# A change to a kernel

A Trainium2 kernel in raw Bass. Each change is traced through the code before it is run; then its result is given, and at the end why.

## The inputs

From the reference program:

~~~python
D_MODEL = 1024
BATCH = 1
SEQ = 256
DEPTH = 2
CHUNK = 64
N_MIXERS = 2
N_CONV_LAYERS = (DEPTH + 1) // 2
N_MLA_LAYERS = DEPTH // 2
CONV_WIDTH = 31
MLA_HEADS = 8
MLA_NOPE = 128
MLA_ROPE = 64
MLA_V = 128
MLA_Q_RANK = 384
MLA_KV_RANK = 256
ROPE_THETA = 10000.0
Q_BLOCK = 128
PEER_HEADS = 8
PEER_N_KEYS = 128
PEER_N_EXPERTS = PEER_N_KEYS * PEER_N_KEYS
PEER_D_QUERY = 256
PEER_TOPK = 16
PEER_TOKEN_BLOCK = 128
LN_EPS = 1e-5
RMS_EPS = 1e-6
DEEPNORM_ALPHA = (2 * DEPTH) ** 0.25
DEEPNORM_BETA = (8 * DEPTH) ** -0.25
kernel_name = 'hybrid_conv_mla_peer_deepnorm'
_drawn_inputs = setup_inputs
def setup_inputs(seed: int = 0) -> dict:
    key = jax.random.key(seed)
    ks = jax.random.split(key, 32)
    f32 = jnp.float32
    D, L, Lc, Lm = D_MODEL, DEPTH, N_CONV_LAYERS, N_MLA_LAYERS
    nrm = lambda k, shape, s: jax.random.normal(k, shape, f32) * s
    gain = lambda k, shape: 1.0 + 0.02 * jax.random.normal(k, shape, f32)
    x = jax.random.normal(ks[0], (BATCH, SEQ, D), f32)
    offsets = jax.random.randint(ks[1], (BATCH, 1), 0, 4096, dtype=jnp.int32)
    positions = offsets + jnp.arange(SEQ, dtype=jnp.int32)[None, :]
    return {
        'x': x,
        'positions': positions,
        'conv_w_in': nrm(ks[2], (Lc, D, 2 * D), D ** -0.5),
        'conv_b_in': nrm(ks[3], (Lc, 2 * D), 0.02),
        'conv_w_dw': nrm(ks[4], (Lc, CONV_WIDTH, D), CONV_WIDTH ** -0.5),
        'conv_b_dw': nrm(ks[5], (Lc, D), 0.02),
        'conv_ln_g': gain(ks[6], (Lc, D)),
        'conv_ln_b': nrm(ks[7], (Lc, D), 0.02),
        'conv_w_out': nrm(ks[8], (Lc, D, D), D ** -0.5 * DEEPNORM_BETA),
        'conv_b_out': nrm(ks[9], (Lc, D), 0.02),
        'mla_w_in': nrm(ks[10], (Lm, D, MLA_Q_RANK + MLA_KV_RANK + MLA_ROPE), D ** -0.5),
        'mla_q_norm': gain(ks[11], (Lm, MLA_Q_RANK)),
        'mla_kv_norm': gain(ks[12], (Lm, MLA_KV_RANK)),
        'mla_w_uq': nrm(ks[13], (Lm, MLA_Q_RANK, MLA_HEADS * (MLA_NOPE + MLA_ROPE)), MLA_Q_RANK ** -0.5),
        'mla_w_uk': nrm(ks[14], (Lm, MLA_KV_RANK, MLA_HEADS * MLA_NOPE), MLA_KV_RANK ** -0.5),
        'mla_w_uv': nrm(ks[15], (Lm, MLA_KV_RANK, MLA_HEADS * MLA_V), MLA_KV_RANK ** -0.5 * DEEPNORM_BETA),
        'mla_w_out': nrm(ks[16], (Lm, MLA_HEADS * MLA_V, D), (MLA_HEADS * MLA_V) ** -0.5 * DEEPNORM_BETA),
        'peer_w_q': nrm(ks[17], (L, D, PEER_HEADS * PEER_D_QUERY), D ** -0.5),
        'peer_sub_keys': nrm(ks[18], (L, 2, PEER_N_KEYS, PEER_D_QUERY // 2), (PEER_D_QUERY // 2) ** -0.5),
        'peer_u': nrm(ks[19], (L, PEER_N_EXPERTS, D), D ** -0.5),
        'peer_v': nrm(ks[20], (L, PEER_N_EXPERTS, D), DEEPNORM_BETA),
        'ln1_g': gain(ks[21], (L, D)),
        'ln1_b': nrm(ks[22], (L, D), 0.02),
        'ln2_g': gain(ks[23], (L, D)),
        'ln2_b': nrm(ks[24], (L, D), 0.02),
    }
def setup_inputs(seed=0):
    import zlib
    import numpy as np
    out = dict(_drawn_inputs(seed))
    spreads = {}
    factors = {'mla_q_norm': 8.0, 'mla_kv_norm': 8.0}
    for name, (base, spread) in spreads.items():
        noise = np.random.default_rng([zlib.crc32(name.encode()), seed]).standard_normal(out[name].shape)
        drawn = base * np.exp(spread * noise) if base else spread * noise
        out[name] = __import__('jax').numpy.asarray(drawn.astype(out[name].dtype))
    for name, factor in factors.items():
        out[name] = (out[name] * factor).astype(out[name].dtype)
    return out
~~~

## The kernel

This version passes the check below. Parts that the changes do not touch are left out, as marked.

~~~python
from contextlib import ExitStack
import concourse.bass as bass
from concourse import mybir
F32 = mybir.dt.float32
F32R = mybir.dt.float32r
F16 = mybir.dt.float16
I32 = mybir.dt.int32
U32 = mybir.dt.uint32
ACT = mybir.ActivationFunctionType
ALU = mybir.AluOpType
AX = mybir.AxisListType
P = 128
D = 1024
T = 256
HALVES = T // P
KD = D // P
DEPTH = 2
ALPHA = float((2 * DEPTH) ** 0.25)
LN_EPS = 1e-5
RMS_EPS = 1e-6
TAPS = 31
PAD = TAPS - 1
ROW = PAD + T + 2
PE_CHUNKS = (2, 3, 4)
# ... lines 25 to 28 left out
KQ, KKV = Q_RANK // P, KV_RANK // P
CHUNK = 64
SCALE = float((NOPE + ROPE) ** -0.5)
MASKED = -1e30
PH = 8
NKEYS = 128
TOPK = 16
HP = 2 * PH
# ... lines 37 to 44 stand in the diff
GATE_SCALE = 2.0 ** 15
assert EARLY + PER_BATCH * BATCHES <= NKEYS
DIAGONALS = 2
STREAM = [("conv_in", 2 * KD), ("conv_out", KD), ("wq0", HP), ("u0", NKEYS), ("v0", NKEYS),
          ("mla_in", KQ + KKV + 2), ("mla_out", KD), ("wq1", HP), ("u1", NKEYS), ("v1", NKEYS)]
FIRST, BLOCKS = {}, {}
_g = 0
for _name, _n in STREAM:
    FIRST[_name], BLOCKS[_name] = _g, _n
    _g += _n
PROJECTED = {"conv_in": 0, "wq0": 2 * KD, "u0": 2 * KD + HP, "mla_in": 2 * KD + HP + NKEYS}
PROJECTED["wq1"] = PROJECTED["mla_in"] + BLOCKS["mla_in"]
PROJECTED["u1"] = PROJECTED["wq1"] + HP
PARTS = 2
PART = KD // PARTS
SPLITS_BEFORE = [PARTS + KD + HALVES * PARTS * _n for _n in range(2 * DEPTH - 1)]
C_BIN, C_BDW, C_LNG, C_LNB, C_TAPS = 0, 2 * KD, 3 * KD, 4 * KD, 5 * KD
# ... lines 62 to 67 left out
def gated_tokens(n):
    return min(T, BATCH * ((n - EARLY) // PER_BATCH + 1))
def program(nc, x_rows, x_cols, positions, conv_par, mla_par, ln_par, keys, w_uq, w_uk, w_uv,
            blocks, out):
    with ExitStack() as ctx:
        def sb(name, shape, dtype=F32):
            return ctx.enter_context(nc.sbuf_tensor(name, shape, dtype))
        def sem(name):
            return ctx.enter_context(nc.semaphore(name))
        big = sb("big", [P, NKEYS, T])
        raw = sb("raw", [P, RING, D])
        high = sb("high", [P, RING, D], F32R)
        low = sb("low", [P, RING, D], F32R)
        xT_high = sb("xT_high", [P, KD, T], F32R)
        xT_low = sb("xT_low", [P, KD, T], F32R)
        x = sb("x", [P, HALVES, D])
        aux = sb("aux", [P, 3 * D])
# ... lines 85 to 93 stand in the diff
        y = ctx.enter_context(nc.psum_tensor("y", [P, 4, 512], F32))
        def room(slot, width, dtype=None):
            flat = big[:].rearrange("p b t -> p (b t)")[:, slot * T:slot * T + width]
            return flat if dtype is None else flat.bitcast(dtype)
        xT_in = room(0, KD * T).rearrange("p (k t) -> p k t", k=KD)
# ... lines 99 to 102 left out
        conv = room(24, KD * T).rearrange("p (k t) -> p k t", k=KD)
        squares = room(32, KD * T).rearrange("p (k t) -> p k t", k=KD)
        diagonals = room(60, len(PE_CHUNKS) * TAPS * P).rearrange("p (c w n) -> p c w n", w=TAPS, n=P)
        mean_c, var_c, std_c, rstd_c = (room(40 + n, T) for n in range(4))
        keysT = room(73, 2 * NKEYS).rearrange("p (s n) -> p s n", s=2)
# ... lines 108 to 125 stand in the diff
        lat_sq = room(7, (KQ + KKV) * T).rearrange("p (k t) -> p k t", t=T)
        pos_i = room(12, T, I32)
        angle, turns, turns_hi, turns_lo = (room(13 + n, T) for n in range(4))
        spare = room(17, T)
        cosT, sinT = room(18, T), room(19, T)
# ... lines 131 to 151 left out
        emptied = sem("emptied")
        xT_in_ok = [sem(f"xT_input_in_{part}") for part in range(PARTS)]
# ... lines 154 to 188 left out
        expo_ok = sem("gates_exponentiated")
        chosen_ok = sem("experts_chosen")
        chosen_mm = sem("chosen_transposed")
        late_ok = sem("late_hidden_made")
        xT_free = sem("xT_slots_free")
# ... lines 194 to 199 stand in the diff
        rms_std = sem("rms_std")
        lat_ok = sem("latent_normalised")
        ang_ok = sem("angles_made")
        trig_ok = sem("sines_made")
        small_mm = sem("small_projection")
# ... lines 205 to 212 left out
        att_t = sem("attention_transposed")
        att_c = sem("attention_probsT")
        att_o = sem("attention_out")
        att_h = sem("attention_out_high")
        att_l = sem("attention_out_low")
# ... lines 218 to 223 stand in the diff
        def _(sp):
            def load(name, c):
                slot = c % RING
                src = blocks[name[:-1] if name[-1] in "01" else name]
                if name[-1] in "01":
                    src = src[int(name[-1])]
                sp.dma_start(raw[:, slot, :], src[c - FIRST[name]]).then_inc(landed[slot], 16)
            for part in range(PARTS):
                ks = slice(PART * part, PART * (part + 1))
                sp.dma_start(xT_in[:, ks, :], x_cols[:, ks, :]).then_inc(xT_in_ok[part], 16)
                if part == 0:
# ... lines 235 to 238 left out
            for name, _ in STREAM:
                for c in range(max(FIRST[name], RING), end_of[name]):
# ... lines 241 to 247 left out
        def make_low(eng, ops, c):
            slot = c % RING
            eng.wait_ge(high_made, c + 1)
            ops.tensor_tensor(low[:, slot, :], raw[:, slot, :], high[:, slot, :].bitcast(F32),
                              ALU.subtract).then_inc(low_made[slot], 1)
        @block.gpsimd
        def _(pool):
            def low_stage(a, b):
                for c in range(a, b):
                    make_low(pool, nc.gpsimd, c)
            nc.gpsimd.iota(iota[:], [[1, P]], base=0, channel_multiplier=0,
# ... lines 259 to 261 left out
            nc.gpsimd.memset(padded[:, :, 0:PAD], 0.0).then_inc(consts, 1)
            pool.wait_ge(pool_fill, 1)
            nc.gpsimd.affine_select(out=ident[:], in_=ident[:], compare_op=ALU.not_equal, fill=1.0,
                                    base=0, pattern=[[-1, P]], channel_multiplier=1).then_inc(consts, 1)
            low_stage(0, FIRST["conv_out"] + RING)
# ... lines 267 to 276 stand in the diff
                    nc.gpsimd.memset(room(108, 4 * 2 * T), 0.0).then_inc(consts, 1)
                    pool.wait_ge(pool_fill, 2)
                    nc.gpsimd.memset(mask[0:CHUNK, CHUNK:P], MASKED).then_inc(consts, 1)
                    nc.gpsimd.memset(mask[0:CHUNK, 3 * P - CHUNK:3 * P], MASKED).then_inc(consts, 1)
                    low_stage(FIRST["mla_out"], end_of["mla_out"])
        @block.tensor
        def _(pe):
            def wait_low(c):
                pe.wait_ge(low_made[c % RING], c // RING + 1)
            def project_block(name, c, splits=None, release=False):
                first = FIRST[name]
# ... lines 288 to 295 left out
                for k in range(KD):
                    if splits is not None and k % PART == 0:
                        wait_xT(splits + k // PART)
                    cols = slice(k * P, (k + 1) * P)
                    for n, (w, m) in enumerate(((high, xT_high), (high, xT_low), (low, xT_high))):
                        mm = nc.tensor.matmul(work[:, bank, 0:T], w[:, s, cols], m[:, k, :],
                                              start=(k == 0 and n == 0),
                                              stop=(k == KD - 1 and n == 2))
                    if release and k == RING - 1:
                        mm.then_inc(xT_free, 1)
                mm.then_inc(block_used, 1)
# ... lines 307 to 314 left out
            def combine_block(a_slot, s, start, stop, halves=range(HALVES)):
                for h in halves:
                    rows = slice(h * P, (h + 1) * P)
                    for n, (a, v) in enumerate(((xT_high, high), (xT_high, low), (xT_low, high))):
                        for m in range(2):
                            mm = nc.tensor.matmul(y[:, 2 * h + m, :], a[:, a_slot, rows],
                                                  v[:, s, m * 512:(m + 1) * 512],
                                                  start=(start and n == 0), stop=(stop and n == 2))
                if HALVES - 1 in halves:
                    mm.then_inc(block_used, 1)
                return mm
            def combine_last(a_slots, g0, wait_block):
                for h in range(HALVES):
                    for n in range(RING):
                        if h == 0:
                            wait_block(g0 + n)
                        mm = combine_block(a_slots[n], (g0 + n) % RING, False, n == RING - 1, (h,))
                    if h == 0:
                        mm.then_inc(y_half, 1)
            def combine_all(name, wait_chunk):
                last = end_of[name] - RING
                def wait_block(g):
                    wait_low(g)
                    wait_chunk(g - FIRST[name])
# ... lines 339 to 341 left out
                combine_last(range(KD - RING, KD), last, wait_block)
            def column_sums(bank, col, src, chunks):
                for n, k in enumerate(chunks):
                    mm = nc.tensor.matmul(work[:, bank, col:col + T], ones[:], src[:, k, :],
                                          start=(n == 0), stop=(n == len(chunks) - 1))
                return mm
            def turn_x(n):
                for h in range(HALVES):
                    for k in range(KD):
# ... lines 351 to 354 left out
                        mm = nc.tensor.transpose(work[:, 2 * h + k // 4, (k % 4) * P:(k % 4 + 1) * P],
# ... lines 356 to 366 left out
            for c, k in enumerate(PE_CHUNKS):
                pe.wait_ge(glu_ok, k + 1)
                for w in range(TAPS):
                    pe.wait_ge(diag_ok, c * TAPS + w + 1)
                    mm = nc.tensor.matmul(y[:, c, 0:T], diagonals[:, c, w, :], padded[:, k, w:w + T],
# ... lines 372 to 375 left out
            for n, k in enumerate(order):
# ... lines 377 to 380 left out
                mm = chunk_sum(0, conv, k, n)
# ... lines 382 to 387 left out
            for layer in range(DEPTH):
                if layer == 1:
# ... lines 390 to 397 left out
                    for j in range(12 + HEADS):
# ... lines 399 to 406 left out
                        for k in range(chunks):
                            mm = nc.tensor.matmul(work[:, j % 4, 0:T], w[:, k, :], latent_n[:, k0 + k, :],
                                                  start=(k == 0), stop=(k == chunks - 1))
                        mm.then_inc(small_mm, 1)
                    def att_scores(h):
                        if h >= 2:
                            pe.wait_ge(att_m, h - 1)
                        for q in range(HALVES):
                            n = (q + 1) * P
                            cols = slice(q * P, q * P + n)
                            rows = slice(q * P, (q + 1) * P)
                            nc.tensor.matmul(work[:, h % 2, cols], queries[:, 4 + h, rows],
                                             keys_n[:, h, 0:n], start=True, stop=False)
                            for s in range(2):
                                mm = nc.tensor.matmul(work[:, h % 2, cols],
# ... lines 422 to 424 left out
                        mm.then_inc(att_s, 1)
                    def att_out(h):
# ... lines 427 to 429 left out
                        for q in range(3):
                            mm = nc.tensor.transpose(work[:, 2, q * P:(q + 1) * P],
                                                     probs[:, h % 2, q * P:(q + 1) * P], ident[:])
                        mm.then_inc(att_t, 1)
                    def att_mix(h):
# ... lines 435 to 440 left out
                        for q, key, start, stop in ((0, 0, True, True), (1, 0, True, False), (1, 1, False, True)):
                            mm = nc.tensor.matmul(work[:, 3, q * P:(q + 1) * P],
# ... lines 443 to 445 left out
                        mm.then_inc(att_o, 1)
# ... lines 447 to 450 left out
                    for h in range(HALVES):
                        for m in range(2):
                            for k in range(KKV):
                                mm = nc.tensor.matmul(y[:, 2 * h + m, :],
# ... lines 455 to 457 left out
                        mm.then_inc(value_mm, 1)
                    first, last = FIRST["mla_out"], end_of["mla_out"] - RING
# ... lines 460 to 473 left out
                    combine_last(range(KD - RING, KD), last, wait_head)
# ... lines 475 to 480 left out
                for h in range(HALVES):
                    for j in range(HP):
                        if j % 4 == 0 and h == 1:
                            pe.wait_ge(score_ok, 8 * layer + j // 4 + 1)
                        mm = nc.tensor.matmul(y[:, j // 4, (j % 4) * P:(j % 4 + 1) * P],
                                              queryT[:, j, h * P:(h + 1) * P], keysT[:, j % 2, :],
                                              start=True, stop=True)
                        if j % 4 == 3:
                            mm.then_inc(score_mm, 1)
                project(f"u{layer}", EARLY, skip=1)
                pe.wait_ge(chosen_ok, layer + 1)
                for q in range(3):
                    for h in range(HALVES):
                        n = 2 * q + h
                        mm = nc.tensor.transpose(y[:, n // 4, (n % 4) * P:(n % 4 + 1) * P],
                                                 chosen[:, q, h * P:(h + 1) * P], ident[:])
                mm.then_inc(chosen_mm, 1)
                def spread(b):
                    before = batches_before(layer)
# ... lines 500 to 511 stand in the diff
                for c in range(u0 + EARLY, u0 + NKEYS):
                    project_block(f"u{layer}", c, release=(c == u0 + NKEYS - 1))
                    b, odd = divmod(c - u0 - EARLY, PER_BATCH)
# ... lines 515 to 520 stand in the diff
                    wait_low(c)
                    pe.wait_ge(a_low, c + 1 - first + NKEYS * layer)
                    combine_block(c % RING, c % RING, c == first, False)
                for c in range(first, end_of[v] - RING):
                    gathered(c)
                last = end_of[v] - RING
                def wait_both(g):
                    wait_low(g)
                    pe.wait_ge(a_low, g + 1 - FIRST[v] + NKEYS * layer)
                combine_last([g % RING for g in range(last, last + RING)], last, wait_both)
# ... lines 531 to 533 left out
        def _(act):
            A = nc.scalar.activation
            def load_table(function, n):
                A(warm[:, n:n + 1], ones[:, 0:1], function)
            def make_high(c):
# ... lines 539 to 542 left out
                A(high[:, slot, :], raw[:, slot, :], ACT.Copy).then_inc(high_made, 1)
            def project(name, empty, first=0):
                g0 = FIRST[name]
# ... lines 546 to 549 left out
            def ln_rows(n, rows=None):
                for r in rows or range(LN_ROWS[n]):
                    act.dma_start(aux[:, r * D:(r + 1) * D],
                                  ln_par[n, r:r + 1, :].to_broadcast([P, D])).then_inc(ln_in[n], 16)
            def std(n, next_blocks=()):
                load_table(ACT.Sqrt, 0)
                for h in range(HALVES):
# ... lines 557 to 560 left out
                    A(stats[:, 30 + h:31 + h], stats[:, 28 + h:29 + h], ACT.Sqrt).then_inc(std_ok, 1)
            def split_xT(n):
                for h in range(HALVES):
                    for part in range(PARTS):
                        act.wait_ge(x_turned, PARTS * (HALVES * n + h) + part + 1)
                        A(xT_high[:, PART * part:PART * (part + 1), h * P:(h + 1) * P],
                          work[:, 2 * h + part, :].rearrange("p (k t) -> p k t", t=P),
                          ACT.Copy).then_inc(xT_hi_ok, 1)
            act.wait_ge(xT_in_ok[0], 16)
            for part in range(PARTS):
                if part > 0:
                    make_high(0)
                    act.wait_ge(xT_in_ok[part], 16)
                ks = slice(PART * part, PART * (part + 1))
                A(xT_high[:, ks, :], xT_in[:, ks, :], ACT.Copy).then_inc(xT_hi_ok, 1)
# ... lines 576 to 579 left out
            def diagonal(n):
                c, w = n // TAPS, n % TAPS
                at = C_TAPS + PE_CHUNKS[c] * TAPS + w
                A(diagonals[:, c, w, :], ident[:], ACT.Identity,
                  scale=conv_p[:, at:at + 1]).then_inc(diag_ok, 1)
            for t in range(2 * KD):
# ... lines 586 to 593 left out
                dst = value_gate if gate else value
# ... lines 595 to 613 left out
            for k in range(KD + 1):
                if k < KD:
                    act.wait_ge(norm_ok, k + 1)
                    A(squares[:, k, :], conv[:, k, :], ACT.Silu,
                      bias=conv_p[:, C_LNB + k:C_LNB + k + 1],
                      scale=conv_p[:, C_LNG + k:C_LNG + k + 1]).then_inc(silu_ok, 1)
# ... lines 620 to 624 left out
            for layer in range(DEPTH):
                if layer == 1:
# ... lines 627 to 634 left out
                    def empty(t, bank):
                        dst = latent[:, t, :] if t < KQ + KKV else k_rot[:, t - KQ - KKV, :]
                        A(dst, work[:, bank, 0:T], ACT.Copy).then_inc(emptied, 1)
                    g0 = FIRST["mla_in"]
                    for t in range(BLOCKS["mla_in"]):
                        if t == BLOCKS["mla_in"] - 1:
                            load_table(ACT.Sqrt, 0)
                            act.wait_ge(rms_var, 1)
                            A(rms[:], rms[:], ACT.Sqrt).then_inc(rms_std, 1)
                        act.wait_ge(block_used, g0 + t + 1)
                        empty(t, (g0 + t) % RING)
                        if t == KQ + KKV - 1:
                            act.wait_ge(emptied, PROJECTED["mla_in"] + t + 1)
                            A(lat_sq[:], latent[:], ACT.Square).then_inc(lat_sq_ok, 1)
# ... lines 649 to 655 left out
                    A(cosT, turns, ACT.Sin).then_inc(trig_ok, 1)
                    for j in range(12 + HEADS):
                        act.wait_ge(small_mm, j + 1)
                        dst = queries[:, j, :] if j < 12 else keys_n[:, j - 12, :]
                        A(dst, work[:, j % 4, 0:T], ACT.Copy).then_inc(small_ok, 1)
                    def exps(h):
                        act.wait_ge(att_m, h + 1)
                        for q in range(HALVES):
                            cols = slice(q * P, q * P + (q + 1) * P)
                            n = 4 * (h % 2) + q
                            mm = A(probs[:, h % 2, cols], probs[:, h % 2, cols], ACT.Exp,
                                   bias=att_st[:, n:n + 1], scale=SCALE,
                                   accum_out=att_st[:, 8 + n:9 + n])
                        mm.then_inc(att_e, 1)
                    def emptyo(h):
                        act.wait_ge(att_o, h + 1)
                        A(xT_high[:, h, :], work[:, 3, 0:T],
                          ACT.Copy).then_inc(att_h, 1)
# ... lines 674 to 676 left out
                    A(values[:, 1, :], y[:, 2:4, :].rearrange("p b n -> p (b n)"),
                      ACT.Copy).then_inc(value_ok[1], 1)
# ... lines 679 to 684 left out
                std(2 * layer, range(FIRST[f"wq{layer}"], FIRST[f"wq{layer}"] + RING))
                split_xT(2 * layer)
                project(f"wq{layer}", lambda t, bank: A(
                    queryT[:, t, :], work[:, bank, 0:T], ACT.Copy).then_inc(emptied, 1))
                u0 = FIRST[f"u{layer}"]
                act.wait_ge(block_used, u0 + 1)
                make_high(u0 + RING)
                for n in range(HALVES * HP // 4):
                    act.wait_ge(score_mm, 8 * layer + n + 1)
                    A(scores[:, 4 * n:4 * n + 4, :].rearrange("p j n -> p (j n)"), y[:, n % 4, :],
                      ACT.Copy).then_inc(score_ok, 1)
                def gelu(n):
                    bank = work[:, bank_of(n), 0:T]
                    if n < EARLY:
                        A(big[:, n, :], bank, ACT.Gelu).then_inc(emptied, 1)
                        return
                    here = gated_tokens(n)
                    if here < T:
                        A(big[:, n, here:T], bank[:, here:T], ACT.Gelu)
                    A(bank[:, 0:here], bank[:, 0:here], ACT.Gelu).then_inc(late_ok, 1)
# ... lines 705 to 707 left out
                for n in range(EARLY):
                    if n == EXP_AT:
                        act.wait_ge(expo_in, layer + 1)
                        A(cand_v, cand_v, ACT.Exp).then_inc(expo_ok, 1)
                    gelu(n)
                    if n + 1 < EARLY:
# ... lines 714 to 721 stand in the diff
                def a_hi(c):
                    A(xT_high[:, c % RING, :], big[:, c - v0, :], ACT.Copy).then_inc(a_high, 1)
                act.wait_ge(gated, batches_before(layer + 1))
                act.wait_ge(xT_free, layer + 1)
                for c in range(v0, v0 + RING):
                    a_hi(c)
                split_after(u0 + NKEYS - 1)
                gelu(NKEYS - 1)
                ln_rows(2 * layer + 1)
                act.wait_ge(emptied, PROJECTED[f"u{layer}"] + NKEYS)
# ... lines 732 to 735 left out
                std(2 * layer + 1, range(FIRST["mla_in"], FIRST["mla_in"] + RING)
                    if layer + 1 < DEPTH else ())
        @block.vector
        def _(dve):
            V = nc.vector
            count = [0]
            def step(ins):
                count[0] += 1
                ins.then_inc(v_step, 1)
                dve.wait_ge(v_step, count[0])
            def step_before(ins):
                count[0] += 1
                ins.then_inc(v_step, 1)
                if count[0] > 1:
                    dve.wait_ge(v_step, count[0] - 1)
            def low_stage(a, b):
                for c in range(a, b):
                    make_low(dve, V, c)
            def layer_norm(n, end, bias_in=False):
                dve.wait_ge(ln_in[n], 16 * LN_ROWS[n])
                for h in range(HALVES):
# ... lines 757 to 769 left out
                    V.tensor_scalar(stats[:, 28 + h:29 + h], stats[:, 25 + 2 * h:26 + 2 * h], LN_EPS,
                                    None, ALU.add).then_inc(var_ok, 1)
# ... lines 772 to 774 left out
                    step(V.reciprocal(stats[:, 32 + h:33 + h], stats[:, 30 + h:31 + h]))
                    parts = (1, PARTS)[h]
                    for part in range(parts):
                        cols = slice(part * D // parts, (part + 1) * D // parts)
                        V.scalar_tensor_tensor(xs[:, cols], xs[:, cols], stats[:, 32 + h:33 + h],
                                               aux[:, D:2 * D][:, cols], ALU.mult,
                                               ALU.add).then_inc(x_ready[h], 1)
            def split_xT(n):
                for h in range(HALVES):
                    for part in range(PARTS):
                        dve.wait_ge(xT_hi_ok, SPLITS_BEFORE[n] + PARTS * h + part + 1)
                        at = (slice(None), slice(PART * part, PART * (part + 1)), slice(h * P, (h + 1) * P))
                        V.tensor_tensor(xT_low[at],
                                        work[:, 2 * h + part, :].rearrange("p (k t) -> p k t", t=P),
                                        xT_high[at].bitcast(F32), ALU.subtract).then_inc(xT_lo_ok, 1)
            def select(layer):
                dve.wait_ge(score_ok, 8 * (layer + 1))
                def top16(lanes, values, indices):
                    best = [values[:, j * TOPK:(j + 1) * TOPK] for j, _, _ in lanes]
                    place = [indices[:, j * TOPK:(j + 1) * TOPK] for j, _, _ in lanes]
                    for (_, row, _), top in zip(lanes, best):
                        step_before(V.max(top[:, 0:8], row))
                    for (_, row, rest), top, at in zip(lanes, best, place):
                        V.max_index(at[:, 0:8], top[:, 0:8], row)
                        step_before(V.match_replace(rest, top[:, 0:8], row, LOWEST))
                    for (_, _, rest), top in zip(lanes, best):
                        step_before(V.max(top[:, 8:16], rest))
# ... lines 802 to 903 stand in the diff
                        make_low(dve, V, u0 + n + RING)
            def combine(layer):
                v0 = FIRST[f"v{layer}"]
                def a_lo(c):
                    dve.wait_ge(a_high, c - v0 + NKEYS * layer + 1)
                    V.tensor_tensor(xT_low[:, c % RING, :], big[:, c - v0, :],
                                    xT_high[:, c % RING, :].bitcast(F32),
                                    ALU.subtract).then_inc(a_low, 1)
                for c in range(v0, v0 + RING):
                    a_lo(c)
                make_low(dve, V, v0 + RING - 1)
                late(layer, NKEYS - 1)
                for c in range(v0 + RING, end_of[f"v{layer}"]):
                    a_lo(c)
                    make_low(dve, V, c)
            for part in range(PARTS):
                ks = slice(PART * part, PART * (part + 1))
                dve.wait_ge(xT_hi_ok, part + 1)
                V.tensor_tensor(xT_low[:, ks, :], xT_in[:, ks, :], xT_high[:, ks, :].bitcast(F32),
                                ALU.subtract).then_inc(xT_lo_ok, 1)
            dve.wait_ge(consts, 4)
            V.tensor_copy(iota16[:], iota[:])
            dve.wait_ge(conv_par_in, 16)
            tap = lambda k, w: conv_p[:, C_TAPS + k * TAPS + w:C_TAPS + k * TAPS + w + 1]
            def glu(k):
                dve.wait_ge(emptied, 2 * k + 2)
                V.tensor_tensor(padded[:, k, PAD:PAD + T], value[:, k, :], value_gate[:, k, :],
                                ALU.mult).then_inc(glu_ok, 1)
            for chunks in DVE_CHUNKS:
                for k in chunks:
                    glu(k)
                for w in range(TAPS):
# ... lines 936 to 938 left out
                    for k in chunks:
                        if w == TAPS - 1:
                            dve.wait_ge(v_step, count[0])
                        if w == 0:
                            dve.wait_ge(glu_ok, k + 1)
                            ins = V.tensor_scalar(conv[:, k, :], padded[:, k, 0:T], tap(k, 0),
                                                  conv_p[:, C_BDW + k:C_BDW + k + 1],
                                                  ALU.mult, ALU.add)
                        else:
                            ins = V.scalar_tensor_tensor(conv[:, k, :], padded[:, k, w:w + T],
# ... lines 949 to 952 left out
                        else:
                            ins.then_inc(conv_done, 1)
# ... lines 955 to 957 left out
            for k in range(KD):
                V.tensor_tensor(conv[:, k, :], conv[:, k, :], mean_c, ALU.subtract).then_inc(mean_ok, 1)
            dve.wait_ge(stat_mm, 2)
            V.tensor_scalar(var_c, work[:, 3, T:2 * T], 1.0 / D, LN_EPS, ALU.mult,
                            ALU.add).then_inc(cvar_ok, 1)
            dve.wait_ge(cstd_ok, 1)
            step(V.reciprocal(rstd_c, std_c))
            for k in range(KD + 2):
                if k < KD:
                    V.tensor_tensor(conv[:, k, :], conv[:, k, :], rstd_c, ALU.mult).then_inc(norm_ok, 1)
                if k >= 2:
                    dve.wait_ge(xT_hi_ok, PARTS + k - 1)
                    V.tensor_tensor(xT_low[:, k - 2, :], squares[:, k - 2, :],
                                    xT_high[:, k - 2, :].bitcast(F32),
                                    ALU.subtract).then_inc(xT_lo_ok, 1)
            dve.wait_ge(x_in, 16 * HALVES)
            dve.wait_ge(ln_in[0], 16 * LN_ROWS[0])
            for h in range(HALVES):
                last = V.scalar_tensor_tensor(x[:, h, :], x[:, h, :], ALPHA, aux[:, 2 * D:3 * D],
# ... lines 977 to 979 left out
            for layer in range(DEPTH):
                if layer == 1:
# ... lines 982 to 1005 left out
                    for part, ks in ((0, range(KQ)), (1, range(KQ, KQ + KKV))):
                        step(V.reciprocal(rms[:, part, :], rms[:, part, :]))
                        for k in ks:
                            last = V.scalar_tensor_tensor(latent_n[:, k, :], latent[:, k, :],
# ... lines 1010 to 1081 left out
    parts, rest = [6.28125], 2 * math.pi - 6.28125
    for _ in range(2):
        scale = 2.0 ** (10 - math.floor(math.log2(rest)))
# ... lines 1085 to 1088 left out
def kernel(x, positions, conv_w_in, conv_b_in, conv_w_dw, conv_b_dw, conv_ln_g, conv_ln_b,
# ... lines 1090 to 1135 left out
    ins = {
        "x_rows": xr.reshape(HALVES, P, D),
        "x_cols": xr.reshape(T, KD, P).transpose(2, 1, 0),
        "positions": arr["positions"].reshape(1, T),
        "conv_par": conv_par,
        "mla_par": mla_par,
# ... lines 1142 to 1153 left out
    ins = {k: np.ascontiguousarray(v) for k, v in ins.items()}
    nc = bacc.Bacc("TRN2", target_bir_lowering=False, num_devices=1)
    aps = {k: nc.dram_tensor(k, v.shape, mybir.dt.from_np(v.dtype), kind="ExternalInput").ap()
# ... lines 1157 to 1159 left out
    rest = [aps[k] for k in ins if k not in names]
# ... lines 1161 to 1163 left out
~~~

## The check

Each version is built for the chip and then run in the instruction-level simulator with its race detector on. The run must end, and the outputs must be finite and agree with the reference within bounds. A version can fail by a data race, a semaphore race, a deadlock, NaN or inf, wrong values, a read of memory that it has not written, or a refusal by the build. The simulator fills memory that was never written with NaN and refuses most reads of bytes that still belong to an earlier tile. The race detector takes semaphore waits and drains, with what follows from them, as order. Queue order serves between TensorE's matmuls and transposes, except in the row-tile case below; on another engine it does not order a compute instruction's write after an earlier compute instruction's read, whatever the distance. It also counts as data races, when nothing orders them, two engines on one PSUM bank and 32-partition quadrant, reads included; two matmuls from different row tiles of one tiling mode into one bank and quadrant; and two Pool instructions in which different Q7 cores both read or both write the same 16 partitions, the cores being counted from each operand's start partition. A wait on an engine's compute instruction covers its earlier compute instructions. Most reads of SBUF or PSUM bytes last written under another tensor's name are refused, padding included.

## Change 1, to the kernel above

~~~diff
--- before.py
+++ after.py
@@ -37,8 +37,11 @@
 LOWEST = -3.0e38
 RING = 3
 BANKS = 4
-EARLY = 56
-EXP_AT = 48
+EARLY = 40
+EXP_AT = 27
+PICK_LOWS = (25, 31)
+TALL, WIDE = 4, 4
+CANDS = TALL * TOPK + (TOPK - TALL) * WIDE
 BATCH = 8
 BATCHES = T // BATCH
 PER_BATCH = 2
@@ -85,9 +88,9 @@
         iota = sb("iota", [P, P])
         ident = sb("ident", [P, P])
         ones = sb("ones", [P, P])
-        chosenT = sb("chosenT", [P, 4, T])
+        index2 = sb("index2", [P, BATCHES, 2, BATCH, 2], F16)
+        gate2 = sb("gate2", [P, BATCHES, 2, BATCH, 2], F16)
         iota16 = sb("iota16", [P, P], F16)
-        gate16 = sb("gate16", [P, T], F16)
         warm = sb("warm", [P, 4])
         stats = sb("stats", [P, 64])
         work = ctx.enter_context(nc.psum_tensor("work", [P, 4, 512], F32))
@@ -108,18 +111,24 @@
         queryT = room(112, HP * T).rearrange("p (j t) -> p j t", j=HP)
         scores = room(96, HALVES * HP * NKEYS).rearrange("p (j n) -> p j n", n=NKEYS)
         top_v = room(80, HALVES * HP * TOPK)
-        top_i = room(82, HALVES * HP * TOPK)
         cand_v = room(84, HALVES * PH * TOPK)
         cand_i = room(85, HALVES * PH * TOPK, U32)
-        rank1_u, rank2_u = room(86, T, U32), room(87, T, U32)
-        rank1, rank2 = room(88, T), room(89, T)
+        in_wide, shift, keep = room(86, T, U32), room(87, T, U32), room(88, T, U32)
+        rank1_u, rank2_u = room(89, T, U32), room(93, T, U32)
         top_u = room(90, HALVES * HP * TOPK, U32)
-        row_a, row_b = [room(92, T), room(86, T)], [room(93, T), room(87, T)]
+        rest = [room(92, NKEYS), room(95, NKEYS)]
         gate_sum = room(94, HALVES * PH)
-        gate_inv = room(95, HALVES * PH)
-        match = room(96, PH * TOPK * TOPK)
-        picked = room(104, PH * TOPK * TOPK)
-        onehots = aux[:].bitcast(F16).rearrange("p (s q t n) -> p s q t n", s=2, q=3, n=NKEYS)
+        gate_inv = room(94, T)[:, P:P + HALVES * PH]
+        gate_scaled = room(90, T)
+        cands = room(112, HALVES * PH * CANDS).rearrange("p (j c) -> p j c", c=CANDS)
+        rank2 = room(119, 2 * T, F16).rearrange("p (s k d) -> p s k d", s=2, d=2)
+        ids16 = room(82, T, F16)
+        match = room(96, 16 * T, F16).rearrange("p (s k i) -> p s k i", s=2, i=TOPK)
+        picked = room(112, 16 * T, F16).rearrange("p (s k i) -> p s k i", s=2, i=TOPK)
+        by8 = room(96, 8 * T, F16).rearrange("p (s k i) -> p s k i", s=2, i=8)
+        by4 = room(104, 4 * T, F16).rearrange("p (s k i) -> p s k i", s=2, i=4)
+        by2 = room(108, 2 * T, F16).rearrange("p (s k i) -> p s k i", s=2, i=2)
+        onehots = aux[:].bitcast(F16).rearrange("p (s q n) -> p s q n", s=2, q=3)
         chosen = aux[:, 16 * P:16 * P + 3 * T].rearrange("p (q t) -> p q t", q=3)
         latent = room(0, (KQ + KKV) * T).rearrange("p (k t) -> p k t", t=T)
         k_rot = room(5, 2 * T).rearrange("p (s t) -> p s t", s=2)
@@ -194,6 +203,7 @@
         hots_ok = sem("onehots_made")
         spread_ok = sem("gates_spread")
         gated = sem("hidden_gated")
+        placed = sem("gates_placed")
         lat_sq_ok = sem("latent_squares")
         rms_mm = sem("rms_sums")
         rms_var = sem("rms_variance")
@@ -218,6 +228,10 @@
         out_ok = sem("output_stored")
         def batches_before(layer):
             return layer * BATCHES
+        def spread_gates(b):
+            q = b % 2
+            return y[:, 2 * q:2 * q + 2, :].rearrange("p u n -> p (u n)").rearrange(
+                "p (t e) -> p e t", e=NKEYS)
         end_of = {name: FIRST[name] + BLOCKS[name] for name in FIRST}
         block = ctx.enter_context(nc.Block())
         @block.sync
@@ -267,10 +281,8 @@
             for layer in range(DEPTH):
                 low_stage(FIRST[f"wq{layer}"], FIRST[f"wq{layer}"] + RING)
                 u0 = FIRST[f"u{layer}"]
-                low_stage(u0 + RING, u0 + EARLY + 4)
-                for b in range((NKEYS - EARLY - 4) // 2):
-                    pool.wait_ge(hots_ok, batches_before(layer) + min(b + 3, BATCHES))
-                    make_low(pool, nc.gpsimd, u0 + EARLY + 5 + 2 * b)
+                low_stage(u0 + RING, u0 + PICK_LOWS[0])
+                low_stage(u0 + PICK_LOWS[1], u0 + EARLY + 4)
                 if layer == 0:
                     low_stage(FIRST["mla_in"], end_of["mla_in"])
                     nc.gpsimd.memset(mask, 0.0).then_inc(pool_fill, 1)
@@ -500,12 +512,14 @@
                     pe.wait_ge(hots_ok, before + b + 1)
                     if b >= 2:
                         pe.wait_ge(gated, before + b - 1)
+                        pe.wait_ge(placed, before + b - 1)
                     q = b % 2
                     for t in range(BATCH):
                         cols = slice(t % 4 * NKEYS, (t % 4 + 1) * NKEYS)
                         for part in range(2):
-                            mm = nc.tensor.matmul(y[:, 2 * q + t // 4, cols], onehots[:, q, 0, t, :],
-                                                  onehots[:, q, 1 + part, t, :],
+                            token = slice(t * NKEYS, (t + 1) * NKEYS)
+                            mm = nc.tensor.matmul(y[:, 2 * q + t // 4, cols], onehots[:, q, 2, token],
+                                                  onehots[:, q, part, token],
                                                   start=(part == 0), stop=(part == 1))
                     mm.then_inc(spread_ok, 1)
                 u0 = FIRST[f"u{layer}"]
@@ -515,6 +529,7 @@
                     if odd and b < BATCHES:
                         spread(b)
                 pe.wait_ge(gated, batches_before(layer + 1))
+                pe.wait_ge(placed, batches_before(layer + 1))
                 v = f"v{layer}"
                 first = FIRST[v]
                 def gathered(c):
@@ -714,8 +729,16 @@
                         split_after(u0 + n + 1)
                 act.wait_ge(chosen_ok, layer + 1)
                 split_after(u0 + EARLY)
+                def place(b):
+                    done = EARLY + PER_BATCH * b
+                    act.wait_ge(spread_ok, batches_before(layer) + b + 1)
+                    A(big[:, done:, b * BATCH:(b + 1) * BATCH], spread_gates(b)[:, done:, :],
+                      ACT.Copy, scale=1.0 / GATE_SCALE).then_inc(placed, 1)
                 for n in range(EARLY, NKEYS - 1):
                     gelu(n)
+                    b, odd = divmod(n - EARLY, PER_BATCH)
+                    if odd and b < BATCHES:
+                        place(b)
                     if n + 1 < NKEYS - 1:
                         split_after(u0 + n + 1)
                 v0 = FIRST[f"v{layer}"]
@@ -802,102 +825,133 @@
                     for (_, _, rest), top, at in zip(lanes, best, place):
                         step_before(V.max_index(at[:, 8:16], top[:, 8:16], rest))
                 for j in range(0, HALVES * HP, 2):
-                    top16([(j + lane, scores[:, j + lane, :], row_b[lane][:, 0:NKEYS])
-                           for lane in range(2)], top_v, top_u)
+                    top16([(j + lane, scores[:, j + lane, :], rest[lane]) for lane in range(2)],
+                          top_v, top_u)
+                tv = top_v.rearrange("p (j s k) -> p j s k", s=2, k=TOPK)
+                rows = HALVES * PH
                 dve.wait_ge(v_step, count[0])
-                step_before(V.tensor_copy(top_i, top_u))
-                tv = top_v.rearrange("p (j s k) -> p j s k", s=2, k=TOPK)
-                for j in range(0, HALVES * PH, 2):
-                    for lane in range(2):
-                        step_before(V.tensor_tensor(
-                            row_a[lane].rearrange("p (a b) -> p a b", b=TOPK),
-                            tv[:, j + lane, 0, :].unsqueeze(2).to_broadcast([P, TOPK, TOPK]),
-                            tv[:, j + lane, 1, :].unsqueeze(1).to_broadcast([P, TOPK, TOPK]), ALU.add))
-                    top16([(j + lane, row_a[lane], row_b[lane]) for lane in range(2)], cand_v, cand_i)
+                for a, b, at, high_ in ((0, TALL, 0, TOPK), (TALL, TOPK, TALL * TOPK, WIDE)):
+                    shape = [P, rows, b - a, high_]
+                    V.tensor_tensor(
+                        cands[:, :, at:at + (b - a) * high_].rearrange("p j (a b) -> p j a b", b=high_),
+                        tv[:, :, 0, a:b].unsqueeze(3).to_broadcast(shape),
+                        tv[:, :, 1, 0:high_].unsqueeze(2).to_broadcast(shape), ALU.add)
+                step(V.tensor_copy(ids16, top_u))
+                for j in range(0, rows, 2):
+                    top16([(j + lane, cands[:, j + lane, :], rest[lane][:, 0:CANDS])
+                           for lane in range(2)], cand_v, cand_i)
                 dve.wait_ge(v_step, count[0])
                 cv = cand_v.rearrange("p (j k) -> p j k", k=TOPK)
-                shape = [P, HALVES * PH, TOPK]
-                step(V.tensor_copy(gate_inv, cv[:, :, 0]))
+                shape = [P, rows, TOPK]
+                V.tensor_copy(gate_inv, cv[:, :, 0])
+                step(V.tensor_scalar(in_wide, cand_i, 6, None, ALU.logical_shift_right))
                 V.tensor_tensor(cv, cv, gate_inv.unsqueeze(2).to_broadcast(shape),
                                 ALU.subtract).then_inc(expo_in, 1)
-                V.tensor_scalar(rank1_u, cand_i, 4, None, ALU.logical_shift_right)
-                step(V.tensor_scalar(rank2_u, cand_i, TOPK - 1, None, ALU.bitwise_and))
-                V.tensor_copy(rank1, rank1_u)
-                step(V.tensor_copy(rank2, rank2_u))
-                m4 = match.rearrange("p (h k i) -> p h k i", k=TOPK, i=TOPK)
-                p4 = picked.rearrange("p (h k i) -> p h k i", k=TOPK, i=TOPK)
-                full = [P, PH, TOPK, TOPK]
-                for h in range(HALVES):
-                    for side, rank in ((0, rank1), (1, rank2)):
-                        rk = rank[:, h * P:(h + 1) * P].rearrange("p (h k) -> p h k", k=TOPK)
-                        ids = top_i[:, h * HP * TOPK:(h + 1) * HP * TOPK].rearrange(
-                            "p (h s i) -> p h s i", s=2, i=TOPK)[:, :, side, :]
-                        step(V.tensor_tensor(match.rearrange("p (k i) -> p k i", i=TOPK),
-                                             rank[:, h * P:(h + 1) * P].unsqueeze(2)
-                                             .to_broadcast([P, P, TOPK]),
-                                             iota[:, 0:TOPK].unsqueeze(1).to_broadcast([P, P, TOPK]),
-                                             ALU.is_equal))
-                        step(V.tensor_tensor(p4, m4, ids.unsqueeze(2).to_broadcast(full), ALU.mult))
-                        step(V.tensor_reduce(chosen[:, side, h * P:(h + 1) * P],
-                                             picked.rearrange("p (k i) -> p k i", i=TOPK),
-                                             AX.X, ALU.add))
+                V.tensor_scalar(shift, in_wide, -2.0, 4.0, ALU.mult, ALU.add)
+                step(V.tensor_scalar(keep, in_wide, float(WIDE - TOPK), TOPK - 1.0,
+                                     ALU.mult, ALU.add))
+                V.tensor_tensor(rank1_u, cand_i, shift, ALU.logical_shift_right)
+                step(V.tensor_tensor(rank2_u, cand_i, keep, ALU.bitwise_and))
+                twice = [P, T, 2]
+                V.scalar_tensor_tensor(rank2[:, 0], in_wide.unsqueeze(2).to_broadcast(twice),
+                                       float(TALL - TALL * TOPK // WIDE),
+                                       rank1_u.unsqueeze(2).to_broadcast(twice), ALU.mult, ALU.add)
+                step(V.tensor_copy(rank2[:, 1], rank2_u.unsqueeze(2).to_broadcast(twice)))
+                lows = list(range(FIRST[f"u{layer}"] + PICK_LOWS[0], FIRST[f"u{layer}"] + PICK_LOWS[1]))
+                pairs = [P, T, TOPK // 2, 2]
+                halved = lambda ap: ap.rearrange("p k (i d) -> p k i d", d=2)
+                for side in range(2):
+                    step_before(V.tensor_tensor(
+                        halved(match[:, side]), rank2[:, side].unsqueeze(2).to_broadcast(pairs),
+                        halved(iota16[:, 0:TOPK].unsqueeze(1).to_broadcast([P, T, TOPK])), ALU.is_equal))
+                    make_low(dve, V, lows[side])
+                ids = ids16.rearrange("p (j s i) -> p j s i", s=2, i=TOPK)
+                full = [P, rows, TOPK, TOPK]
+                for side in range(2):
+                    step_before(V.tensor_tensor(
+                        picked[:, side].rearrange("p (j k) i -> p j k i", k=TOPK),
+                        match[:, side].rearrange("p (j k) i -> p j k i", k=TOPK),
+                        ids[:, :, side, :].unsqueeze(2).to_broadcast(full), ALU.mult))
+                    make_low(dve, V, lows[2 + side])
+                for n, (dst, src) in enumerate(((by8, picked), (by4, by8), (by2, by4))):
+                    wide = dst.shape[-1]
+                    for side in range(2):
+                        step_before(V.tensor_tensor(dst[:, side], src[:, side, :, 0:wide],
+                                                    src[:, side, :, wide:2 * wide], ALU.add))
+                    if n < 2:
+                        make_low(dve, V, lows[4 + n])
+                for side in range(2):
+                    step_before(V.tensor_tensor(chosen[:, side, :], by2[:, side, :, 0],
+                                                by2[:, side, :, 1], ALU.add))
                 dve.wait_ge(expo_ok, layer + 1)
                 step(V.tensor_reduce(gate_sum, cv, AX.X, ALU.add))
                 step(V.reciprocal(gate_inv, gate_sum))
                 V.tensor_tensor(chosen[:, 2, :].rearrange("p (j k) -> p j k", k=TOPK), cv,
                                 gate_inv.unsqueeze(2).to_broadcast(shape),
                                 ALU.mult).then_inc(chosen_ok, 1)
+            pairs = [P, 2 * BATCH, NKEYS // 2, 2]
+            def in_pairs(ap):
+                return ap.rearrange("p (t n d) -> p t n d", n=NKEYS // 2, d=2)
             def make_onehots(layer, b):
                 q, before = b % 2, batches_before(layer)
                 if b >= 2:
                     dve.wait_ge(spread_ok, before + b - 1)
-                for t in range(BATCH):
-                    i1, i2, g_high, g_low = (chosenT[:, n, b * BATCH + t:b * BATCH + t + 1]
-                                             for n in range(4))
-                    V.tensor_scalar(onehots[:, q, 0, t, :], iota16[:], i2, None, ALU.is_equal)
-                    V.tensor_scalar(onehots[:, q, 1, t, :], iota16[:], i1, g_high,
-                                    ALU.is_equal, ALU.mult)
-                    last = V.tensor_scalar(onehots[:, q, 2, t, :], iota16[:], i1, g_low,
-                                           ALU.is_equal, ALU.mult)
-                last.then_inc(hots_ok, 1)
+                each = iota16[:].unsqueeze(1).to_broadcast([P, 2 * BATCH, NKEYS])
+                step(V.tensor_tensor(
+                    in_pairs(onehots[:, q, 1:3].rearrange("p q n -> p (q n)")),
+                    each.rearrange("p t (n d) -> p t n d", d=2),
+                    index2[:, b].rearrange("p s t d -> p (s t) d").unsqueeze(2).to_broadcast(pairs),
+                    ALU.is_equal))
+            def scale_onehots(layer, b):
+                q = b % 2
+                for part in range(2):
+                    ins = V.tensor_tensor(
+                        in_pairs(onehots[:, q, part]), in_pairs(onehots[:, q, 1]),
+                        gate2[:, b, part].unsqueeze(2).to_broadcast([P, BATCH, NKEYS // 2, 2]),
+                        ALU.mult)
+                ins.then_inc(hots_ok, 1)
             def gate(layer, b):
-                q, before = b % 2, batches_before(layer)
+                before = batches_before(layer)
                 done = EARLY + PER_BATCH * b
-                dve.wait_ge(spread_ok, before + b + 1)
+                dve.wait_ge(placed, before + b + 1)
                 dve.wait_ge(emptied, PROJECTED[f"u{layer}"] + done)
-                gates = y[:, 2 * q:2 * q + 2, :].rearrange("p u n -> p (u n)").rearrange(
-                    "p (t e) -> p e t", e=NKEYS)
-                hid = big[:, :, b * BATCH:(b + 1) * BATCH]
-                V.tensor_scalar(hid[:, done:, :], gates[:, done:, :], 1.0 / GATE_SCALE, None, ALU.mult)
-                V.scalar_tensor_tensor(hid[:, 0:done, :], gates[:, 0:done, :], 1.0 / GATE_SCALE,
-                                       hid[:, 0:done, :], ALU.mult, ALU.mult).then_inc(gated, 1)
+                hid = big[:, 0:done, b * BATCH:(b + 1) * BATCH]
+                V.scalar_tensor_tensor(hid, spread_gates(b)[:, 0:done, :], 1.0 / GATE_SCALE, hid,
+                                       ALU.mult, ALU.mult).then_inc(gated, 1)
             def late(layer, n):
                 here = gated_tokens(n)
                 dve.wait_ge(late_ok, layer * (NKEYS - EARLY) + n - EARLY + 1)
-                dve.wait_ge(gated, batches_before(layer) + here // BATCH)
+                dve.wait_ge(placed, batches_before(layer) + here // BATCH)
                 V.tensor_tensor(big[:, n, 0:here], work[:, bank_of(n), 0:here], big[:, n, 0:here],
                                 ALU.mult).then_inc(emptied, 1)
             def gate_blocks(layer):
                 u0 = FIRST[f"u{layer}"]
                 dve.wait_ge(chosen_mm, layer + 1)
-                V.tensor_copy(chosenT[:, 0:2, :].rearrange("p q t -> p (q t)"), y[:, 0, :])
-                scaled = chosenT[:, 3, :]
-                step(V.tensor_scalar(scaled, y[:, 1, 0:T], GATE_SCALE, None, ALU.mult))
-                step(V.tensor_copy(gate16[:], scaled))
-                step(V.tensor_copy(chosenT[:, 2, :], gate16[:]))
-                step(V.tensor_tensor(scaled, scaled, chosenT[:, 2, :], ALU.subtract))
-                make_onehots(layer, 0)
-                make_onehots(layer, 1)
+                twice = [P, BATCHES, BATCH, 2]
+                def by_batch(ap):
+                    return ap.rearrange("p (b t) -> p b t", t=BATCH).unsqueeze(3).to_broadcast(twice)
+                step(V.tensor_scalar(gate_scaled, y[:, 1, 0:T], GATE_SCALE, None, ALU.mult))
+                V.tensor_copy(gate2[:, :, 1], by_batch(gate_scaled))
+                for s in range(2):
+                    step(V.tensor_copy(index2[:, :, s], by_batch(y[:, 0, s * T:(s + 1) * T])))
+                step(V.tensor_tensor(gate2[:, :, 0], by_batch(gate_scaled), gate2[:, :, 1],
+                                     ALU.subtract))
+                for b in range(2):
+                    make_onehots(layer, b)
+                    scale_onehots(layer, b)
                 for b in range(BATCHES):
                     n = EARLY + PER_BATCH * b
+                    make_low(dve, V, u0 + n + 4)
                     gate(layer, b)
-                    make_low(dve, V, u0 + n + 4)
                     late(layer, n)
                     late(layer, n + 1)
                     if b + 2 < BATCHES:
                         make_onehots(layer, b + 2)
+                    make_low(dve, V, u0 + n + 5)
+                    if b + 2 < BATCHES:
+                        scale_onehots(layer, b + 2)
                 for n in range(EARLY + PER_BATCH * BATCHES, NKEYS - 1):
-                    if n % 2 == 0 and n + 4 < NKEYS:
+                    if n + 4 < NKEYS:
                         make_low(dve, V, u0 + n + 4)
                     late(layer, n)
                     if n >= NKEYS - RING:
~~~

### Trace

1. Hunks in order.
- Constants: EARLY 56→40, EXP_AT 48→27, PICK_LOWS (25, 31), CANDS = 4*16 + 12*4 = 112.
- Buffers: `chosenT`, `gate16` go; `index2`, `gate2` (F16) come.
- Rooms: the select scratch in `big` slots 82-127 is laid out again; `onehots` becomes [s, q, n].
- Semaphore `placed`; view `spread_gates`.
- Pool: lows u0+25..30 and all from u0+44 dropped.
- PE: `spread` waits also on `placed`; operands are 2 (stationary) and part (moving).
- ACT: `place(b)` writes gates to `big` from y.
- DVE: select, one-hots, gate, late and low order rewritten.

2. Space. Removed: 4*256*4 + 512 = 4608 bytes. Added: each F16 buffer is 32*2*8*2*2 = 2048, together 4096. It shrinks by 512 bytes.

3. Do the candidates still hold the top 16? A pair (a, b) can be needed only if (a+1)(b+1) <= 16. For a >= 4 that gives b <= 2, below WIDE = 4. Index 70: `in_wide` = 1, shift 2, keep 3, `rank1_u` = 17, 17 - 12 = 5, rank2 = 2; and 64 + 1*4 + 2 = 70. Index 35: shift 4, rank1 2, rank2 3. Decoding is right at both ends, 111 giving (15, 3).

4. Do the rooms collide? `cands` takes 1792 words, slots 112-118, over `queryT`; `score_ok` at 8*(layer+1) follows every scores matmul, so its reads are over. `rank2` is 119-120, and `picked` 112-127 overlaps both. Match side 0 (count c) reads slot 119; match side 1 (c+1) waits c; picked side 0 writes 112-119 after that wait; picked side 1 writes 120-127 after the wait on c+1. `by8` (96-103) overwrites match side 0, read by picked side 0 (c+2), which the wait after picked side 1 covers. `by4` at 104-107 overwrites match side 1, covered by the wait on c+3. `by2` at 108-109 and the `chosen` sums follow the same stagger: each reads the same side of an operation two counts back. These overlaps are ordered.

5. Other scratch: `gate_inv` is words 128-143 of slot 94, `gate_sum` words 0-15. `gate_scaled` takes slot 90 after `top_u` was copied by a stepped instruction. `place(0)` writes slot 90, but follows `spread_ok`, hence `hots_ok`, hence the stepped reads of `gate_scaled`. No overlap is left open.

6. Low blocks. Pool now makes up to u0+24, then 31..43. DVE's `lows` are 25..30, with indices 0-1, 2-3 and 4-5 used: six. ACT stops at n == 27 for `expo_in`, which DVE gives before its first of these lows. Low 30 needs high 30, made by the printed pattern around n = 26, before the Exp. Batch 0 makes 44 and 45, batch 31 (n = 102) 106 and 107, the tail n = 104..123 makes 108..127. Each block is made once.

7. Can the gate loop deadlock? Trip b=5: n = 50. `make_low` of 54 needs ACT's split after block 51; PE needs low 51 (trip 3, n+5 with n=46) and the bank of block 47 (trip 3). `gate(5)` needs `placed` 6, from `place(5)` at ACT n = 51, which needs spread 5; that needs `hots_ok` 6 (end of trip 3) and `gated`, `placed` 4. All lie earlier. First trip: 40..43 are Pool's, one-hots 0 and 1 come before the loop. The last, b=31, needs one-hots 31 from trip 29. No cycle appears; the body of `split_after` is left out, and its callers are unchanged in kind.

8. PSUM y banks. Spread b uses banks 2q, 2q+1. ACT reads them in `place` after `spread_ok`; DVE reads them in `gate` after `placed`; PE rewrites them for b+2 only with `gated` and `placed` at before+b+1. DVE's copies of the transposed choices in banks 0-1 precede `hots_ok`. One engine per bank at any time.

9. `big` columns. `place(b)` writes rows done: and columns 8b..8b+7. `gelu(n)` writes columns from `here` = 8(b+1) up; `late` waits `placed` at before + here//8 = b+1. Rows below done belong to `gate`. For n=41: place covers columns 0-7, late multiplies 0-7, gelu holds 8-255. Disjoint and ordered.

10. One-hots, shapes first. `make_onehots` writes `onehots[:, q, 1:3]`, 2048 elements as [16, 64, 2], slot 1 from index side 0 and slot 2 from side 1. The matmul takes slot 2 (i2) stationary and slots 0 and 1 (i1 times gate low and high) moving, the same roles as before. Three free dimensions per operand fit the three 3-D patterns that the Trainium skill's page on DVE scalar operands gives for tensor_tensor. It is stepped, so the scale reads finished data; `spread_ok` frees the slots for b+2.

11. Now the pair in `scale_onehots`. Part 0: `in_pairs(onehots[:, q, part])` = slot 0 is written from `in_pairs(onehots[:, q, 1])`. Part 1 writes slot 1 in place. So is part 0's read of slot 1 finished before part 1 writes slot 1? Between them stand no `step`, no `step_before`, no wait and no drain: the loop runs from one `ins = V.tensor_tensor(` straight to the next, and only the last gets `.then_inc(hots_ok, 1)`. For b=0, q=0 part 0 reads F16 words 1024-2047 of `aux`, and part 1 writes exactly those words.

12. Does anything else order it? The `step` in `make_onehots` lies before both. The `hots_ok` increment lies after both. Both are DVE instructions, and the check states that queue order off TensorE does not order a write after an earlier read, whatever the distance. The Trainium skill's VectorE page says that the DRAIN between DVE operations is a start-to-start gap, not a data-visibility fence. The select code in step 4 puts v_step waits around exactly such reuses. Here none stands, so the access pair is unordered on every schedule, in all 32 batches of both layers.

13. Weighing. Values, space, low order, y banks and deadlock all trace clean. The fault is the write of one-hot slot 1 by part 1 against part 0's read, first met at batch 0 of layer 0. Elementwise values would probably come out right, so the forecast is a report by the race detector.

Verdict before the run: it fails with a data race (chance of passing: 8 in 100).

### Result

The version passed the check. It also gave the right result on a Trainium2 chip.

## Why change 1 passed

A near version failed with a data race:

~~~text
PsumBankConflict: PSUM bank conflict (core 0): DVE READ(y) and the earlier Activation READ(y) both use PSUM bank 4, partitions 0-31, and nothing orders them: the earlier instruction is Activation instruction #309 and engine DVE is only synchronized with Activation instructions through #302.
Prior Instruction I-16354 : ACT Activation wait:S[gates_spread]>=1 out=[dt.float32@big_set+10240:[[32768, 128], [256, 88], [1, 8]]] in=[dt.float32@y_set+40:[[2048, 128], [1, 88], [128, 8]], 0, 0.000030517578125, 0] func=ActivationFunctionType.Copy  update:S[gates_placed]++1
[cut]
~~~

From that version to this one:

~~~diff
--- before.py
+++ after.py
@@ -914,5 +914,5 @@
                 before = batches_before(layer)
                 done = EARLY + PER_BATCH * b
-                dve.wait_ge(spread_ok, before + b + 1)
+                dve.wait_ge(placed, before + b + 1)
                 dve.wait_ge(emptied, PROJECTED[f"u{layer}"] + done)
                 hid = big[:, 0:done, b * BATCH:(b + 1) * BATCH]
@@ -942,6 +942,6 @@
                 for b in range(BATCHES):
                     n = EARLY + PER_BATCH * b
+                    make_low(dve, V, u0 + n + 4)
                     gate(layer, b)
-                    make_low(dve, V, u0 + n + 4)
                     late(layer, n)
                     late(layer, n + 1)
~~~

The tightest place is y, which now has two readers. `place(b)` on ACT copies rows `done:` of `spread_gates(b)`, and `gate` on DVE reads rows `0:done` of the same banks. The rows differ, the banks do not. The rule, in the check's text and in the Trainium skill's PSUM page, is that two engines on one bank and quadrant collide, reads included.

`dve.wait_ge(placed, before + b + 1)` keeps them apart: `placed` rises only when the copy completes, and the copy waited for `spread_ok`, so the spread is covered too. PE refills the pair only after `gated` and `placed` reach before + b - 1, which are batch b-2's reads.

The near version waited on `spread_ok` there. Its message shows this race: the ACT copy starting at `y_set+40`, 88 rows by 8 tokens, is `place(0)`; the DVE read is likely `gate(0)`. Both use PSUM bank 4, the first bank of y behind the four of `work`. ACT waited `S[gates_spread]>=1`, the same event, so nothing separated the reads. The Trainium skill measured ScalarE reads against VectorE reads raising the collision on trn2, so that fault is real on the chip; the near version there is not run.

The trace in hindsight. Step 12 went wrong in what it drew from "so the access pair is unordered on every schedule": a certain report. It took the check's sentence on a write after an earlier read as certain to fire on `scale_onehots`, and supported it with the VectorE page, whose measured stale cases are reads after writes, not this. The printed code shows that part 0 reads slot 1 through `in_pairs(onehots[:, q, 1])`, and part 1 reads and writes that slot in place through the same pattern, on the same engine. A part 1 write would have to overtake an earlier instruction's read of the same element.

No report came and the chip's result was right. Why the detector accepts the pair, against the check's wording, no message shows; the in-place read is a likely reason only. Step 13 carried the error into the forecast.

Step 8 did reach the place that matters and closed it with the right wait, and step 13 rightly counts the y banks as clean. The recounted slots, lows, semaphore values and candidate indices agree with the code.

To carry over. When a read of one PSUM bank and quadrant is split between ScalarE and VectorE, check that the second reader waits on the first reader's completion, not only on the matmul that both waited for. Do not treat a VectorE in-place rewrite behind an earlier VectorE read of the same pattern as a certain report.
